# A change to a kernel

A Trainium2 kernel in Tile. Each change is traced through the code before it is run; then its result is given, and at the end why.

## The inputs

From the reference program:

~~~python
D_MODEL = 1024
BATCH = 1
SEQ = 256
DEPTH = 1
CHUNK = 64
Q_BLOCK = 2 * CHUNK
HEAD_DIM = 64
N_FOX_HEADS = 8
N_SB_HEADS = 8
FOX_WIDTH = N_FOX_HEADS * HEAD_DIM
SB_WIDTH = N_SB_HEADS * HEAD_DIM
MIX_WIDTH = FOX_WIDTH + SB_WIDTH
IN_COLS = 3 * FOX_WIDTH + N_FOX_HEADS + 3 * SB_WIDTH
PEER_HEADS = 8
PEER_N_KEYS = 128
PEER_N_EXPERTS = PEER_N_KEYS * PEER_N_KEYS
PEER_TOPK = 16
PEER_D_KEY = 256
PEER_HALF = PEER_D_KEY // 2
PEER_TOKEN_BLOCK = 128
N_MOD = 6
EPS = 1e-6
DEPTH_2 = 2
N_EVEN = (DEPTH_2 + 1) // 2
N_ODD = DEPTH_2 // 2
DIFF_HEADS = 4
DIFF_QK_DIM = 64
DIFF_V_DIM = 2 * DIFF_QK_DIM
ATTN_Q_BLOCK = 128
MOBA_HEADS = 4
MOBA_HEAD_DIM = 128
MOBA_BLOCK = 256
MOBA_TOPK = 3
MOBA_Q_CHUNK = 64
DIFF_QK_W = DIFF_HEADS * 2 * DIFF_QK_DIM
DIFF_V_W = DIFF_HEADS * DIFF_V_DIM
MOBA_W = MOBA_HEADS * MOBA_HEAD_DIM
HY_IN_W = 2 * DIFF_QK_W + DIFF_V_W + 3 * MOBA_W
HY_MIX_W = DIFF_V_W + MOBA_W
GLA_HEADS = 4
GLA_K_W = D_MODEL // 2
GLA_V_W = D_MODEL
GLA_GATE_RANK = 16
def setup_inputs(seed=0):
    out = dict(first_inputs(seed))
    for name, value in second_inputs(seed + 1).items():
        if name != "x":
            out[name + "_2"] = value
    return out
def setup_inputs(seed=0):
    import zlib
    import numpy as np
    out = dict(_drawn_inputs(seed))
    spreads = {}
    factors = {'diff_lambda_2': 4.63, 'diff_subln_2': 8.0, 'gla_b_gate_2': 8.0, 'gla_norm_2': 8.0}
    for name, (base, spread) in spreads.items():
        noise = np.random.default_rng([zlib.crc32(name.encode()), seed]).standard_normal(out[name].shape)
        drawn = base * np.exp(spread * noise) if base else spread * noise
        out[name] = jnp.asarray(drawn.astype(out[name].dtype))
    for name, factor in factors.items():
        out[name] = (out[name] * factor).astype(out[name].dtype)
    return out
~~~

## The kernel

This version passes the check below. Parts that the changes do not touch are left out, as marked.

~~~python
import math
from contextlib import ExitStack
import concourse.bass as bass
from concourse import mybir
F32 = mybir.dt.float32
F32R = mybir.dt.float32r
BF16 = mybir.dt.bfloat16
U32 = mybir.dt.uint32
U8 = mybir.dt.uint8
AF = mybir.ActivationFunctionType
ALU = mybir.AluOpType
AX = mybir.AxisListType
P = 128
T = 256
D = 1024
KD = 8
NEG = -1e30
ALPHA = 4 ** 0.25
NH_RING = 19
NBIG = 13
_COLS = [("c", 8), ("b_ada", 48), ("g_mix", 8), ("g_ffn", 8), ("g_fox", 1), ("g_sb", 1), ("b_f", 1),
         ("b_gate", 4), ("gla_norm", 2), ("subln", 1), ("mg", 16), ("mb", 16), ("fg", 16), ("fb", 16), ("g_fin", 8)]
_CO = {}
# ... lines 24 to 27 left out
NCOLS = _o
_CC = [("ident", 128), ("foxm", 128), ("sbm", 128), ("negu", 128), ("ones", 128), ("nones", 128),
       ("iota", 128), ("iota16", 16), ("e8", 8)]
_KO = {}
# ... lines 32 to 35 left out
NCONST = _o
LEVELS = [64, 32, 16, 8, 4, 2, 1, 0]
class Kern:
    def __init__(self, nc, tc, A):
        self.nc, self.tc, self.A = nc, tc, A
        self.n = 0
        self.rr = 0
    def nm(self, s):
        self.n += 1
        return f"{s}_{self.n}"
    def t(self, pool, shape, dt=F32, tag=None, bufs=None):
        return pool.tile(shape, dt, name=self.nm(tag), tag=tag, **({} if bufs is None else {"bufs": bufs}))
    def pa(self):
        return self.t(self.psa, [P, 512], F32, "a")
    def pg(self):
        return self.t(self.psg, [P, 512], F32, "g")
    def pacc(self):
        return self.t(self.psc, [P, 512], F32, "acc")
    def tap(self, name, idx, ap):
        if name in self.A:
            self.nc.sync.dma_start(idx(self.A[name]), ap)
    def col(self, name, j=0, w=1):
        o, _ = _CO[name]
        return self.cols[:, o + j:o + j + w]
    def cst(self, name):
        o, w = _KO[name]
        return self.const[:, o:o + w]
    def load(self, src):
        raw = self.t(self.pw, [P, 1024], F32, "raw")
        self.nc.sync.dma_start(raw, src)
        return raw
    def split(self, raw, lo_eng=None):
        nc = self.nc
        hi = self.t(self.pw, [P, 1024], F32R, "wh")
        nc.scalar.copy(hi, raw)
        lo = self.t(self.pw, [P, 1024], F32R, "wl")
        if lo_eng is None:
            self.rr += 1
            lo_eng = nc.gpsimd if self.rr % 3 == 0 else nc.vector
        lo_eng.tensor_sub(lo, raw, hi.bitcast(F32))
        return hi, lo
    def wblock(self, src, lo_eng=None):
        return self.split(self.load(src), lo_eng)
    def mm3(self, out, L, R, start, stop):
        mm = self.nc.tensor.matmul
        mm(out, L[0], R[0], start=start, stop=False)
        mm(out, L[0], R[1], start=False, stop=False)
        mm(out, L[1], R[0], start=False, stop=stop)
    def feat(self, out, src, X, lo_eng=None):
        hi, lo = self.wblock(src, lo_eng)
        hv = hi.rearrange("p (k n) -> p k n", k=KD)
        lv = lo.rearrange("p (k n) -> p k n", k=KD)
        for k in range(KD):
            self.mm3(out, (hv[:, k, :], lv[:, k, :]), (X[0][:, k, :], X[1][:, k, :]), k == 0, k == KD - 1)
    def rows(self, acc, W, XT, first, last):
        mm = self.nc.tensor.matmul
        for tb in range(2):
            xh = XT[0][:, tb * P:(tb + 1) * P]
            xl = XT[1][:, tb * P:(tb + 1) * P]
            ops = [(xh, W[0]), (xh, W[1]), (xl, W[0])]
            for i, (x, w) in enumerate(ops):
                for hf in range(2):
                    mm(acc[tb][hf], x, w[:, hf * 512:(hf + 1) * 512],
                       start=first and i == 0, stop=last and i == 2)
    def token_major(self, srcs, X, lo_eng=None):
        acc = [[self.pacc() for _ in range(2)] for _ in range(2)]
        for k, s in enumerate(srcs):
            W = self.wblock(s, lo_eng)
            self.rows(acc, W, (X[0][:, k, :], X[1][:, k, :]), k == 0, k == len(srcs) - 1)
        return acc
    def rsqrt(self, v, n):
        nc = self.nc
        y = self.t(self.ps, [P, 8], F32, "rs_y")[:, :n]
        t = self.t(self.ps, [P, 8], F32, "rs_t")[:, :n]
        out = self.t(self.ps, [P, 8], F32, "rs_o")[:, :n]
        nc.scalar.activation(y, v, AF.Ln)
        nc.scalar.activation(y, y, AF.Exp, scale=-0.5)
        nc.vector.tensor_mul(t, y, v)
        nc.vector.scalar_tensor_tensor(t, t, -0.5, y, op0=ALU.mult, op1=ALU.mult)
        nc.vector.scalar_tensor_tensor(out, t, 1.5, y, op0=ALU.add, op1=ALU.mult)
        return out
    def transpose_split(self, xs, a, b=None):
        nc = self.nc
        hi = self.t(self.px, [P, KD, T], F32R, "xh")
        lo = self.t(self.px, [P, KD, T], F32R, "xl")
        ident = self.cst("ident")
        for kk in range(0, KD, 2):
            tp = self.pg()
            for j in range(2):
                for tb in range(2):
                    nc.tensor.transpose(tp[:, j * T + tb * P:j * T + (tb + 1) * P],
                                        xs[tb][:, (kk + j) * P:(kk + j + 1) * P], ident)
            for j in range(2):
                k = kk + j
                f = self.t(self.ps, [P, T], F32, "xf")
                src = tp[:, j * T:(j + 1) * T]
                if b is None:
                    nc.vector.tensor_scalar(f, src, a(k), None, op0=ALU.mult)
                else:
                    nc.vector.tensor_scalar(f, src, a(k), b(k), op0=ALU.mult, op1=ALU.add)
                nc.scalar.copy(hi[:, k, :], f)
                nc.vector.tensor_sub(lo[:, k, :], f, hi[:, k, :].bitcast(F32))
        return hi, lo
    def rms_rows(self, x, eps, out):
        nc = self.nc
        sq = self.t(self.ps, [P, D], BF16, "junk", bufs=1)
        ss = self.t(self.ps, [P, 1], F32, "ss")
        nc.scalar.activation(sq, x, AF.Square, accum_out=ss)
        v = self.t(self.ps, [P, 1], F32, "v")
        nc.vector.tensor_scalar(v, ss, 1.0 / D, eps, op0=ALU.mult, op1=ALU.add)
        r = self.rsqrt(v, 1)
        nc.vector.tensor_scalar(out, x, r, None, op0=ALU.mult)
    def bcast_row(self, src):
        b = self.t(self.pe, [P, D], F32, "bc", bufs=2)
        self.nc.sync.dma_start(b, src.to_broadcast([P, D]))
        return b
    def run(self, upto=99):
        nc, tc = self.nc, self.tc
        PS = bass.MemoryType.PSUM
        with ExitStack() as es:
            pool = lambda n, bufs, **k: es.enter_context(tc.tile_pool(name=n, bufs=bufs, **k))
            self.pc = pool("pc", 1)
            self.pw = pool("pw", 3)
            self.px = pool("px", 1)
            self.pr = pool("pr", 2)
            self.ps = pool("ps", 2)
            self.psa = pool("psa", 2, space=PS)
            self.psg = pool("psg", 2, space=PS)
            self.psc = pool("psc", 4, space=PS)
            self.pd = pool("pd", 1, space=bass.MemoryType.DRAM)
            self.setup()
            with tc.tile_pool(name="pe", bufs=1) as self.pe:
                self.first_mix()
            if upto < 2:
                return
            with tc.tile_pool(name="pp", bufs=1) as self.pe:
                self.peer()
            if upto < 3:
                return
            with tc.tile_pool(name="p2", bufs=1) as self.pe:
                self.hybrid()
                if upto < 4:
                    return
                self.ffn(0)
                if upto < 5:
                    return
                self.gla()
                if upto < 6:
                    return
                self.ffn(1)
    def load(self, src):
        raw = self.t(self.pw, [P, 1024], F32, "raw", bufs=4)
        self.nc.sync.dma_start(raw, src)
        return raw
    def setup(self):
        nc, A = self.nc, self.A
        self.cols = self.t(self.pc, [P, NCOLS], F32, "cols")
        nc.sync.dma_start(self.cols, A["cols"])
        self.const = self.t(self.pc, [P, NCONST], F32, "const")
        nc.sync.dma_start(self.const, A["const"])
        self.x = []
        for tb in range(2):
            x = self.t(self.pr, [P, D], F32, "xr")
            nc.sync.dma_start(x, A["x"][tb * P:(tb + 1) * P, :])
            self.x.append(x)
        self.identb = self.t(self.pc, [P, P], BF16, "identb")
        self.foxmb = self.t(self.pc, [P, P], BF16, "foxmb")
        self.sbmb = self.t(self.pc, [P, P], BF16, "sbmb")
    def mod_acc(self, j):
        nc = self.nc
        acc = self.t(self.pe, [P, 1024], F32, "macc", bufs=2)
        for k in range(KD):
            w = self.load(self.A["w_ada"][k * P:(k + 1) * P, j * 1024:(j + 1) * 1024])
            if k == 0:
                nc.vector.tensor_scalar(acc, w, self.cs[:, k:k + 1], None, op0=ALU.mult)
            else:
                nc.vector.scalar_tensor_tensor(acc, w, self.cs[:, k:k + 1], acc, op0=ALU.mult, op1=ALU.add)
        return acc
    def mod_cols(self, acc, ps, o):
        for m in range(8):
            self.nc.tensor.matmul(ps[:, o + m:o + m + 1], acc[:, m * P:(m + 1) * P], self.cst("ones")[:, 0:1],
                                  start=True, stop=True)
    def mod_affine(self, j, g):
        nc = self.nc
        a = self.t(self.pc, [P, 8], F32, f"a{j}")
        b = self.t(self.pc, [P, 8], F32, f"b{j}")
        sh = self.mod_acc(j)
        ps = self.pg()
        self.mod_cols(sh, ps, 0)
        nc.vector.tensor_tensor(b, ps[:, 0:8], self.col("b_ada", 8 * j, 8), ALU.add)
        sc = self.mod_acc(j + 1)
        self.mod_cols(sc, ps, 8)
        nc.vector.scalar_tensor_tensor(a, ps[:, 8:16], 1.0, self.col("b_ada", 8 * j + 8, 8), op0=ALU.add, op1=ALU.add)
        nc.vector.tensor_mul(a, a, self.col(g, 0, 8))
        return a, b
    def mod_bcast(self, j, tag):
        nc = self.nc
        out = self.t(self.pc if tag == "gt2" else self.pe, [P, 1024], F32, tag)
        br = self.bcast_row(self.A["b_ada"][0:1, j * 1024:(j + 1) * 1024])
        acc = self.mod_acc(j)
        for hf in range(2):
            ps = self.pg()
            nc.tensor.matmul(ps, self.cst("ones"), acc[:, hf * 512:(hf + 1) * 512], start=True, stop=True)
            nc.vector.tensor_tensor(out[:, hf * 512:(hf + 1) * 512], ps, br[:, hf * 512:(hf + 1) * 512], ALU.add)
        return out
    def first_mix(self):
        nc, A = self.nc, self.A
        self.cs = self.t(self.pc, [P, 8], F32, "cs")
        nc.scalar.activation(self.cs, self.col("c", 0, 8), AF.Silu)
        xn = []
        for tb in range(2):
            o = self.t(self.pe, [P, D], F32, "xn", bufs=2)
            self.rms_rows(self.x[tb], 1e-6, o)
            xn.append(o)
        nc.vector.tensor_copy(self.identb, self.cst("ident"))
        nc.vector.tensor_copy(self.foxmb, self.cst("foxm"))
        nc.vector.tensor_copy(self.sbmb, self.cst("sbm"))
        a, b = self.mod_affine(0, "g_mix")
        X = self.transpose_split(xn, lambda k: a[:, k:k + 1], lambda k: b[:, k:k + 1])
        def ft(i, scale=None):
            ps = self.pa()
            self.feat(ps[:, :T], A["w_in_f"][i], X)
            o = self.t(self.pe, [P, T], F32, "qk", bufs=10)
            if scale is None:
                nc.scalar.copy(o, ps[:, :T])
            else:
                nc.scalar.mul(o, ps[:, :T], scale)
            return o
        ps = self.pa()
        self.feat(ps[:, :T], A["w_in_f"][16], X)
        z = self.t(self.pe, [8, T], F32, "fz")
        nc.vector.tensor_scalar(z, ps[0:8, :T], self.col("b_f")[0:8], None, op0=ALU.add)
        l = self.t(self.pe, [8, T], F32, "fl")
        nc.scalar.activation(l, z, AF.Abs)
        nc.scalar.activation(l, l, AF.Exp, scale=-1.0)
        nc.scalar.activation(l, l, AF.Ln, bias=1.0)
        lf = self.t(self.pe, [8, T], F32, "lf")
        nc.vector.scalar_tensor_tensor(lf, z, 0.0, l, op0=ALU.min, op1=ALU.subtract)
        Fc = self.t(self.pe, [8, T], F32, "Fc")
        nF = self.t(self.pe, [8, T], F32, "nF")
        nc.vector.tensor_tensor_scan(Fc, self.cst("ones")[0:8, 0:1].to_broadcast([8, T]), lf, 0.0, ALU.mult, ALU.add)
        nc.vector.tensor_scalar(nF, Fc, -1.0, None, op0=ALU.mult)
        self.tap("d_lf", lambda o: o, Fc)
        fq, fk = ft(0, 0.125), ft(1)
        vacc = self.token_major([A["w_in_v"][k] for k in range(KD)], X)
        V = []
        for tb in range(2):
            v = self.t(self.pe, [P, D], F32, "V", bufs=2)
            for hf in range(2):
                (nc.vector.tensor_copy if hf else nc.scalar.copy)(v[:, hf * 512:(hf + 1) * 512], vacc[tb][hf])
            V.append(v)
        of = [self.pacc() for _ in range(2)]
        ob = [self.pacc() for _ in range(2)]
        S = self.t(self.pe, [P, 2, 8], F32, "S")
        later = []
        for i in range(4):
            if i:
                fq, fk = ft(4 * i, 0.125), ft(4 * i + 1)
            for j in range(2):
                self.fox_head(2 * i + j, fq, fk, V, Fc, nF, of, S)
            sq, sk = ft(4 * i + 2, 0.125), ft(4 * i + 3)
            for j in range(2):
                self.sb_head(2 * i + j, sq, sk, V, ob)
            if i == 0:
                gt1 = self.mod_bcast(2, "gt1")
            if i == 1:
                a2, b2 = self.mod_affine(3, "g_ffn")
            if i == 2:
                self.gt2 = self.mod_bcast(5, "gt2")
        R = self.t(self.pe, [P, 2, 8], F32, "R")
        nc.vector.reciprocal(R, S)
        mixed = [self.t(self.pe, [P, D], F32, "xn", bufs=2) for _ in range(2)]
        for tb in range(2):
            self.head_norm(of[tb], 8, 64, 1e-6, mixed[tb][:, 0:512], r=R[:, tb, :])
            self.head_norm(ob[tb], 8, 64, 1e-6, mixed[tb][:, 512:1024])
        Y = self.transpose_split(mixed, lambda k: self.col("g_fox" if k < 4 else "g_sb"))
        acc = self.token_major([A["w_out"][k * P:(k + 1) * P, :] for k in range(KD)], Y)
        xn = []
        for tb in range(2):
            x1 = self.x[tb]
            for hf in range(2):
                sl = slice(hf * 512, (hf + 1) * 512)
                m = self.t(self.pe, [P, 512], F32, "m512", bufs=2)
                nc.vector.tensor_tensor(m, acc[tb][hf], gt1[:, sl], ALU.mult)
                nc.vector.tensor_tensor(x1[:, sl], m, self.x[tb][:, sl], ALU.add)
            self.tap("d_x1", lambda o: o[tb * P:(tb + 1) * P, :], x1)
            o = self.t(self.pe, [P, D], F32, "xn", bufs=2)
            self.rms_rows(x1, 1e-6, o)
            xn.append(o)
        self.X2 = self.transpose_split(xn, lambda k: a2[:, k:k + 1], lambda k: b2[:, k:k + 1])
    def head_norm(self, o, nh, dh, eps, out, r=None):
        nc = self.nc
        sq = self.t(self.pe, [P, 512], F32, "m512", bufs=2)
        nc.scalar.activation(sq, o, AF.Square)
        ss = self.t(self.ps, [P, 8], F32, "hss")[:, :nh]
        nc.vector.tensor_reduce(ss, sq.rearrange("p (h d) -> p h d", h=nh), AX.X, ALU.add)
        v = self.t(self.ps, [P, 8], F32, "hv")[:, :nh]
        if r is not None:
            nc.vector.tensor_mul(ss, ss, r)
            nc.vector.tensor_mul(ss, ss, r)
        nc.vector.tensor_scalar(v, ss, 1.0 / dh, eps, op0=ALU.mult, op1=ALU.add)
        f = self.rsqrt(v, nh)
        if r is not None:
            g = self.t(self.ps, [P, 8], F32, "hg")[:, :nh]
            nc.vector.tensor_mul(g, f, r)
            f = g
        if out is not None:
            nc.vector.tensor_tensor(out.rearrange("p (h d) -> p h d", h=nh), o.rearrange("p (h d) -> p h d", h=nh),
                                    f.unsqueeze(2).to_broadcast([P, nh, dh]), ALU.mult)
        return f
    def softmax_rows(self, L, sums, scale=1.0):
        nc = self.nc
        nm = self.t(self.ps, [P, 2], F32, "nm", bufs=4)
        nc.vector.tensor_reduce(nm[:, 0:1], L[:, 0:128], AX.X, ALU.max, negate=True)
        nc.vector.tensor_reduce(nm[:, 1:2], L[:, 128:384], AX.X, ALU.max, negate=True)
        if scale != 1.0:
            nc.vector.tensor_scalar(nm, nm, scale, None, op0=ALU.mult)
        p = self.t(self.pe, [P, 384], F32, "prob", bufs=4)
        nc.scalar.activation(p[:, 0:128], L[:, 0:128], AF.Exp, bias=nm[:, 0:1], scale=scale, accum_out=sums[0])
        nc.scalar.activation(p[:, 128:384], L[:, 128:384], AF.Exp, bias=nm[:, 1:2], scale=scale, accum_out=sums[1])
        return p
    def probs_t(self, p):
        nc = self.nc
        tp = self.pg()
        for i in range(3):
            nc.tensor.transpose(tp[:, i * P:(i + 1) * P], p[:, i * P:(i + 1) * P], self.cst("ident"))
        pt = self.t(self.pe, [P, 384], F32, "probt", bufs=3)
        nc.vector.tensor_copy(pt, tp[:, 0:384])
        return pt
    def av(self, o, pt, V, c0, w, o0, first):
        mm = self.nc.tensor.matmul
        kw = dict(skip_group_check=True)
        mm(o[0][:, o0:o0 + w], pt[:, 0:128], V[0][:, c0:c0 + w], start=first, stop=True, **kw)
        mm(o[1][:, o0:o0 + w], pt[:, 128:256], V[0][:, c0:c0 + w], start=first, stop=False, **kw)
        mm(o[1][:, o0:o0 + w], pt[:, 256:384], V[1][:, c0:c0 + w], start=False, stop=True, **kw)
    def causal_mask(self, L):
        mm = self.nc.tensor.matmul
        mm(L[:, 0:128], self.identb, self.foxmb, start=False, stop=True, skip_group_check=True)
        mm(L[:, 256:384], self.identb, self.foxmb, start=False, stop=True, skip_group_check=True)
    def fox_head(self, h, fq, fk, V, Fc, nF, of, S):
# ... lines 376 to 379 left out
        L = self.pa()
        kw = dict(skip_group_check=True)
        mm(L[:, 0:128], q[:, 0:128], k[:, 0:128], start=True, stop=False, **kw)
        mm(L[:, 128:384], q[:, 128:256], k, start=False, stop=False, **kw)
        mm(L[:, 0:128], Fc[:, 0:128], e.to_broadcast([8, 128]), start=False, stop=False, **kw)
        mm(L[:, 0:128], e.to_broadcast([8, 128]), nF[:, 0:128], start=False, stop=False, **kw)
        mm(L[:, 128:384], Fc[:, 128:256], e.to_broadcast([8, 256]), start=False, stop=False, **kw)
        mm(L[:, 128:384], e.to_broadcast([8, 128]), nF, start=False, stop=False, **kw)
        self.causal_mask(L)
        p = self.softmax_rows(L, (S[:, 0, h:h + 1], S[:, 1, h:h + 1]))
        self.av(of, self.probs_t(p), V, 64 * h, 64, 64 * h, h == 0)
    def sb_head(self, h, sq, sk, V, ob):
        nc = self.nc
        mm = nc.tensor.matmul
        kw = dict(skip_group_check=True)
        p0 = 64 * (h % 2)
        q, k = sq[p0:p0 + 64], sk[p0:p0 + 64]
        Z = self.pa()
        mm(Z[:, 0:256], k[:, 0:128], q, start=True, stop=False, **kw)
        mm(Z[:, 256:384], k[:, 128:256], q[:, 128:256], start=False, stop=False, **kw)
        mm(Z[:, 0:128], self.identb, self.sbmb, start=False, stop=False, **kw)
        mm(Z[:, 256:384], self.identb, self.sbmb, start=False, stop=False, **kw)
        z = Z[:, 0:384]
        l = self.t(self.pe, [P, 384], F32, "sbl", bufs=3)
        nc.scalar.activation(l, z, AF.Abs)
        nc.scalar.activation(l, l, AF.Exp, scale=-1.0)
        nc.scalar.activation(l, l, AF.Ln, bias=1.0)
        L = self.t(self.pe, [P, 384], F32, "sbL", bufs=3)
        nc.vector.scalar_tensor_tensor(L, z, 0.0, l, op0=ALU.max, op1=ALU.add)
        mm(Z[:, 0:256], self.cst("negu"), L[:, 0:256], start=False, stop=False, **kw)
        mm(Z[:, 256:384], self.cst("negu"), L[:, 256:384], start=False, stop=True, **kw)
        mm(Z[:, 128:256], self.cst("nones"), L[:, 256:384], start=False, stop=True, **kw)
        a = self.t(self.pe, [P, 384], F32, "prob", bufs=4)
        nc.scalar.activation(a, z, AF.Exp)
        self.av(ob, a, V, 512 + 64 * h, 64, 64 * h, h == 0)
    def top16(self, src, vals, idx):
        nc = self.nc
        w = self.t(self.pe, [P, 256], F32, "w1", bufs=8)[:, :src.shape[1]]
        nc.vector.max(vals[:, 0:8], src)
        nc.vector.max_index(idx[:, 0:8], vals[:, 0:8], src)
        nc.vector.match_replace(w, vals[:, 0:8], src, NEG)
        nc.vector.max(vals[:, 8:16], w)
        nc.vector.max_index(idx[:, 8:16], vals[:, 8:16], w)
    def route(self, h, tb, q, keys, tv, I):
        nc = self.nc
        ps = self.pg()
# ... lines 426 to 429 left out
        sc = self.t(self.pe, [P, 256], F32, "w1", bufs=8)
        nc.scalar.copy(sc, ps[:, 0:256])
        hv = self.t(self.pe, [P, 2, 16], F32, "hv2", bufs=2)
        hx = self.t(self.pe, [P, 2, 16], U32, "hx", bufs=2)
        for p in range(2):
            self.top16(sc[:, p * P:(p + 1) * P], hv[:, p, :], hx[:, p, :])
        cand = self.t(self.pe, [P, 16, 16], F32, "w1", bufs=8)
        nc.vector.tensor_tensor(cand, hv[:, 0, :].unsqueeze(2).to_broadcast([P, 16, 16]),
                                hv[:, 1, :].unsqueeze(1).to_broadcast([P, 16, 16]), ALU.add)
        tp = self.t(self.pe, [P, 16], U32, "tp", bufs=2)
        self.top16(cand.rearrange("p a b -> p (a b)"), tv[:, h, :], tp)
# ... lines 441 to 444 left out
        for p in range(2):
            m = self.t(self.pe, [P, 16, 16], F32, "w1", bufs=8)
            nc.vector.tensor_tensor(m, io.unsqueeze(1).to_broadcast([P, 16, 16]),
                                    pos[:, p, :].unsqueeze(2).to_broadcast([P, 16, 16]), ALU.is_equal)
            nc.vector.tensor_tensor(m, m, hx[:, p, :].unsqueeze(1).to_broadcast([P, 16, 16]), ALU.mult)
            nc.vector.tensor_reduce(I[p][:, h * 16:(h + 1) * 16], m, AX.X, ALU.add)
    def gates(self, tv, I):
        nc = self.nc
        e = self.t(self.pe, [P, 8, 16], F32, "ge", bufs=2)
        nc.vector.tensor_tensor(e, tv, tv[:, :, 0:1].to_broadcast([P, 8, 16]), ALU.subtract)
        nc.scalar.activation(e, e, AF.Exp)
        s = self.t(self.pe, [P, 8], F32, "gsum", bufs=2)
        nc.vector.tensor_reduce(s, e, AX.X, ALU.add)
        nc.vector.reciprocal(s, s)
        nc.vector.tensor_tensor(e, e, s.unsqueeze(2).to_broadcast([P, 8, 16]), ALU.mult)
        ps = self.pg()
        for n, src in enumerate((I[0], I[1], e.rearrange("p a b -> p (a b)"))):
            nc.tensor.transpose(ps[:, n * P:(n + 1) * P], src, self.cst("ident"))
        T3 = self.t(self.pe, [P, 3, P], F32, "T3", bufs=2)
        nc.scalar.copy(T3.rearrange("p a b -> p (a b)"), ps[:, 0:384])
        g2 = self.t(self.pe, [P, 2, P], F32R, "g2", bufs=2)
        nc.scalar.copy(g2[:, 0, :], T3[:, 2, :])
        nc.vector.tensor_sub(g2[:, 1, :], T3[:, 2, :], g2[:, 0, :].bitcast(F32))
        return T3, g2
    def spread(self, tb, T3, g2, Gd):
        nc = self.nc
        io = self.cst("iota")
        for tg in range(8):
            st = self.t(self.pe, [P, P, 16], F32, "gs", bufs=3)
            for b4 in range(4):
                ps = self.pacc()
                t0 = tg * 16 + b4 * 4
                o2 = self.t(self.pe, [P, 4, P], F32R, "o2", bufs=2)
                nc.vector.tensor_tensor(o2, io.unsqueeze(1).to_broadcast([P, 4, P]),
                                        T3[:, 1, t0:t0 + 4].unsqueeze(2).to_broadcast([P, 4, P]), ALU.is_equal)
                for tt in range(4):
                    t = t0 + tt
                    o1 = self.t(self.pe, [P, 2, P], F32R, "o1", bufs=4)
                    nc.vector.scalar_tensor_tensor(o1, io.unsqueeze(1).to_broadcast([P, 2, P]), T3[:, 0, t:t + 1],
                                                   g2[:, :, t:t + 1].bitcast(F32).to_broadcast([P, 2, P]),
                                                   op0=ALU.is_equal, op1=ALU.mult)
                    sl = ps[:, tt * P:(tt + 1) * P]
                    nc.tensor.matmul(sl, o2[:, tt, :], o1[:, 0, :], start=True, stop=False)
                    nc.tensor.matmul(sl, o2[:, tt, :], o1[:, 1, :], start=False, stop=True)
                nc.scalar.copy(st[:, :, b4 * 4:b4 * 4 + 4].rearrange("p i t -> p t i"),
                               ps.rearrange("p (t i) -> p t i", t=4))
            nc.sync.dma_start(Gd[tb * 8 + tg], st.rearrange("p i t -> p (i t)"))
    def peer(self):
        nc, A = self.nc, self.A
        X = self.X2
        kt = self.t(self.pe, [P, 2048], F32, "gs", bufs=3)
        nc.sync.dma_start(kt, A["keys"])
        keys = [kt[:, 0:1024], kt[:, 1024:2048]]
        Gd = self.t(self.pd, [16, P, 2048], F32, "Gd")
        tv = [self.t(self.pe, [P, 8, 16], F32, "tv", bufs=2) for _ in range(2)]
        I = [[self.t(self.pe, [P, P], F32, f"I{p}", bufs=2) for p in range(2)] for _ in range(2)]
        for h in range(8):
            q = []
            for p in range(2):
                ps = self.pa()
                self.feat(ps[:, :T], A["w_query"][2 * h + p], X, nc.gpsimd)
                o = self.t(self.pe, [P, T], F32, "qr", bufs=3)
                nc.scalar.copy(o, ps[:, :T])
                q.append(o)
            for tb in range(2):
                self.route(h, tb, q, keys, tv[tb], I[tb])
        for tb in range(2):
            T3, g2 = self.gates(tv[tb], I[tb])
            self.spread(tb, T3, g2, Gd)
        NG = P // 4
        Hs = {}
        def down(g):
            H = self.t(self.pe, [P, 4, T], F32, "H", bufs=NH_RING)
            Hs[g] = H
            for j in range(2):
                ps = self.pa()
                for n in range(2):
                    self.feat(ps[:, n * T:(n + 1) * T], A["down"][4 * g + 2 * j + n], X,
                              nc.gpsimd if g < NH_RING or n else nc.vector)
                nc.scalar.activation(H[:, 2 * j:2 * j + 2, :].rearrange("p a b -> p (a b)"), ps, AF.Gelu)
        acc = [[None] * 2 for _ in range(2)]
        Gt = {}
        def up(g):
            H = Hs.pop(g)
            if g % 2 == 0:
                G = self.t(self.pe, [P, 16, 8, 16], F32, "gs", bufs=3)
                nc.sync.dma_start(G.rearrange("p g i t -> p g (i t)"),
                                  Gd[:, :, g * 64:g * 64 + 128].rearrange("g p n -> p g n"))
                Gt[0] = G
            G = Gt[0]
            for j in range(4):
                e = 4 * g + j
                W = self.wblock(A["up"][e], nc.gpsimd if g >= NG - NH_RING and j % 2 else nc.vector)
                a = self.t(self.pe, [P, T], F32, "w1", bufs=8)
                nc.vector.tensor_tensor(a.rearrange("p (g t) -> p g t", g=16),
                                        H[:, j, :].rearrange("p (g t) -> p g t", g=16), G[:, :, e % 8, :], ALU.mult)
                ah = self.t(self.pe, [P, T], F32R, "w1", bufs=8)
                al = self.t(self.pe, [P, T], F32R, "w1", bufs=8)
                nc.scalar.copy(ah, a)
                nc.vector.tensor_sub(al, a, ah.bitcast(F32))
                if e == 0:
                    for tb in range(2):
                        for hf in range(2):
                            acc[tb][hf] = self.pacc()
                self.rows(acc, W, (ah, al), e == 0, e == P - 1)
        for g in range(NH_RING):
            down(g)
        for g in range(NG):
            up(g)
            if g + NH_RING < NG:
                down(g + NH_RING)
        gf = self.t(self.pe, [P, D], F32, "H", bufs=NH_RING)
        nc.sync.dma_start(gf, A["g_final"].to_broadcast([P, D]))
        xn = []
        for tb in range(2):
            y = self.t(self.pe, [P, D], F32, "H", bufs=NH_RING)
            for hf in range(2):
                sl = slice(hf * 512, (hf + 1) * 512)
                nc.vector.tensor_tensor(y[:, sl], acc[tb][hf], self.gt2[:, sl], ALU.mult)
                nc.vector.tensor_tensor(y[:, sl], y[:, sl], self.x[tb][:, sl], ALU.add)
            o = self.t(self.pe, [P, D], F32, "H", bufs=NH_RING)
            self.rms_rows(y, 1e-6, o)
            x2 = self.x[tb]
            nc.gpsimd.tensor_tensor(x2, o, gf, ALU.mult)
            xn.append(o)
            self.tap("d_x2", lambda o: o[tb * P:(tb + 1) * P, :], x2)
        self.X3 = self.transpose_split(xn, lambda k: self.col("g_fin", k))
    def residual_norm(self, acc, n, l, final=False):
        nc = self.nc
        rg, rb = (2 * n) * 2 + l, (2 * n + 1) * 2 + l
        g = self.bcast_row(self.A["ln_rows"][rg:rg + 1, :])
        b = self.bcast_row(self.A["ln_rows"][rb:rb + 1, :])
        xs = []
        for tb in range(2):
            y = self.t(self.pe, [P, D], F32, "y", bufs=2)
            st = self.t(self.ps, [P, 2, 6], F32, "bn")
            for hf in range(2):
                sl = slice(hf * 512, (hf + 1) * 512)
                nc.vector.scalar_tensor_tensor(y[:, sl], self.x[tb][:, sl], ALPHA, acc[tb][hf], op0=ALU.mult, op1=ALU.add)
                nc.vector.bn_stats(st[:, hf, :], y[:, sl])
            mv = self.t(self.ps, [P, 2], F32, "mv")
            nc.vector.bn_aggr(mv, st)
            v = self.t(self.ps, [P, 1], F32, "v")
            nc.vector.tensor_scalar(v, mv[:, 1:2], 1e-5, None, op0=ALU.add)
            r = self.rsqrt(v, 1)
            xh = self.t(self.pe, [P, D], F32, "xhat", bufs=2)
            nc.vector.tensor_scalar(xh, y, mv[:, 0:1], r, op0=ALU.subtract, op1=ALU.mult)
            xs.append(xh)
        X = None
        if not final:
            gc, bc = ("mg", "mb") if n == 0 else ("fg", "fb")
            X = self.transpose_split(xs, lambda k: self.col(gc, 8 * l + k), lambda k: self.col(bc, 8 * l + k))
        for tb in range(2):
            x = self.x[tb]
            eng = nc.vector if final else nc.gpsimd
            eng.tensor_tensor(x, xs[tb], g, ALU.mult)
            eng.tensor_tensor(x, x, b, ALU.add)
            self.tap(("d_xm" if n == 0 else "d_xf") + str(l), lambda o: o[tb * P:(tb + 1) * P, :], x)
            if final:
                nc.sync.dma_start(self.A["out"][0, tb * P:(tb + 1) * P, :], x)
        return X
    def values(self, srcs, X):
        nc = self.nc
        acc = self.token_major(srcs, X)
        V = []
        for tb in range(2):
            v = self.t(self.pe, [P, D], F32, "V", bufs=2)
            for hf in range(2):
                (nc.vector.tensor_copy if hf else nc.scalar.copy)(v[:, hf * 512:(hf + 1) * 512], acc[tb][hf])
            V.append(v)
        return V
    def rope(self, n, X, tab):
        nc = self.nc
        ps = self.pa()
        for r in range(2):
            self.feat(ps[:, r * T:(r + 1) * T], self.A["hy_f"][n + r], X)
        src = ps.rearrange("p (r t) -> p r t", r=2)
        cs = self.t(self.pe, [P, 2, 2, T], F32, "big", bufs=NBIG)
        for s in range(2):
            nc.vector.tensor_tensor(cs[:, s], src, tab[s].unsqueeze(1).to_broadcast([P, 2, T]), ALU.mult)
        c, s = cs[:, 0], cs[:, 1]
        o = self.t(self.pe, [P, 2, T], F32, "big", bufs=NBIG)
        nc.gpsimd.tensor_tensor(o[:, 0, :], c[:, 0, :], s[:, 1, :], ALU.subtract)
        nc.gpsimd.tensor_tensor(o[:, 1, :], c[:, 1, :], s[:, 0, :], ALU.add)
        return o
    def rope_logits(self, q, k, p0, w):
        mm = self.nc.tensor.matmul
        L = self.pa()
        kw = dict(skip_group_check=True)
        q, k = q[p0:p0 + w], k[p0:p0 + w]
        for r in range(2):
            mm(L[:, 0:128], q[:, r, 0:128], k[:, r, 0:128], start=r == 0, stop=False, **kw)
            mm(L[:, 128:384], q[:, r, 128:256], k[:, r, :], start=False, stop=False, **kw)
        self.causal_mask(L)
        return L
    def hybrid(self):
        nc, A = self.nc, self.A
        X = self.X3
        tab = self.t(self.pe, [P, 4, T], F32, "big", bufs=NBIG)
        nc.sync.dma_start(tab.rearrange("p a t -> p (a t)"), A["rope"])
        lm = self.t(self.pe, [P, 4, 64], F32, "lam")
        nc.sync.dma_start(lm.rearrange("p a t -> p (a t)"), A["lam"].to_broadcast([P, 256]))
        pr = self.t(self.pe, [P, 2, 64], F32, "lamp")
        lmv = lm.rearrange("p (a b) d -> p a b d", b=2)
# ... lines 649 to 652 left out
        lam = self.t(self.pe, [P, 1], F32, "lam1")
        nc.vector.scalar_tensor_tensor(lam, ls[:, 0:1], 0.8 - 0.6 * math.exp(0.0), ls[:, 1:2], op0=ALU.add, op1=ALU.subtract)
        td, tm = (tab[:, 0, :], tab[:, 1, :]), (tab[:, 2, :], tab[:, 3, :])
        V = None
        od = om = None
        S = self.t(self.pe, [P, 2, 4], F32, "S")
        for n in range(2):
            q, k = self.rope(4 * n, X, td), self.rope(4 * n + 2, X, td)
            if n == 0:
                V = self.values([A["hy_v"][kk] for kk in range(KD)], X)
# ... lines 663 to 666 left out
        for n in range(2):
            q, k = self.rope(8 + 4 * n, X, tm), self.rope(8 + 4 * n + 2, X, tm)
            for hh in range(2):
                h = 2 * n + hh
                L = self.rope_logits(q, k, 64 * hh, 64)
                p = self.softmax_rows(L, (S[:, 0, h:h + 1], S[:, 1, h:h + 1]), scale=128 ** -0.5)
                self.av(om, self.probs_t(p), V, 512 + 128 * h, 128, 128 * h, h == 0)
        R = self.t(self.pe, [P, 2, 4], F32, "R")
# ... lines 675 to 678 left out
        for tb in range(2):
            self.head_norm(od[tb], 4, 128, 1e-5, mixed[tb][:, 0:512])
            nc.vector.tensor_tensor(mixed[tb][:, 512:1024].rearrange("p (h d) -> p h d", h=4),
                                    om[tb].rearrange("p (h d) -> p h d", h=4),
                                    R[:, tb, :].unsqueeze(2).to_broadcast([P, 4, 128]), ALU.mult)
        Y = self.transpose_split(mixed, lambda k: sub if k < 4 else self.cst("ones")[:, 0:1])
        acc = self.token_major([A["hy_out"][k * P:(k + 1) * P, :] for k in range(KD)], Y)
        self.X4 = self.residual_norm(acc, 0, 0)
    def diff_head(self, h, q, k, V, lam, od):
        nc = self.nc
        ps, rs = [], []
        for m in range(2):
            L = self.rope_logits(q, k, 32 * ((2 * h + m) % 4), 32)
            s = self.t(self.pe, [P, 2], F32, "dsum", bufs=4)
            ps.append(self.softmax_rows(L, (s[:, 0:1], s[:, 1:2]), scale=0.125))
            nc.vector.reciprocal(s, s)
            rs.append(s)
        nc.vector.tensor_scalar(rs[1], rs[1], lam, None, op0=ALU.mult)
        w = self.t(self.pe, [P, 384], F32, "prob", bufs=4)
        for qt, sl in ((0, slice(0, 128)), (1, slice(128, 384))):
            nc.vector.tensor_scalar(ps[1][:, sl], ps[1][:, sl], rs[1][:, qt:qt + 1], None, op0=ALU.mult)
            nc.vector.scalar_tensor_tensor(w[:, sl], ps[0][:, sl], rs[0][:, qt:qt + 1], ps[1][:, sl],
                                           op0=ALU.mult, op1=ALU.subtract)
        self.av(od, self.probs_t(w), V, 128 * h, 128, 128 * h, h == 0)
    def ffn(self, l):
        nc, A = self.nc, self.A
        X = self.X4
        acc = [[self.pacc() for _ in range(2)] for _ in range(2)]
        NF = 32
        def up(f):
            ps = self.pa()
            self.feat(ps[:, :T], A[f"w1_{l}"][f], X)
            r = self.t(self.pe, [P, T], F32, "fr", bufs=2)
            nc.scalar.activation(r, ps[:, :T], AF.Relu)
            s = self.t(self.pe, [P, T], F32, "fs", bufs=2)
            nc.vector.tensor_tensor(s, r, r, ALU.mult)
            hi = self.t(self.pe, [P, T], F32R, "fh", bufs=3)
            lo = self.t(self.pe, [P, T], F32R, "fl2", bufs=3)
            nc.scalar.copy(hi, s)
            nc.vector.tensor_sub(lo, s, hi.bitcast(F32))
            return hi, lo
        cur = up(0)
        for f in range(NF):
            nxt = up(f + 1) if f + 1 < NF else None
            W = self.wblock(A[f"w2_{l}"][f])
            self.rows(acc, W, cur, f == 0, f == NF - 1)
            cur = nxt
        self.X4 = self.residual_norm(acc, 1, l, final=l == 1)
    def gla(self):
        nc, A = self.nc, self.A
        mm = nc.tensor.matmul
        X = self.X4
        B4 = lambda tag, bufs=1: self.t(self.pe, [P, 8, P], F32, "big", bufs=NBIG)
        masks = self.t(self.pe, [P, 8, P], U8, "masks")
        mf = self.t(self.pe, [P, 1024], F32, "y", bufs=2)
        nc.sync.dma_start(mf, A["masks"])
        nc.gpsimd.tensor_copy(masks.rearrange("p a b -> p (a b)"), mf)
        gup = self.t(self.pe, [16, 512], F32, "gup")
        nc.sync.dma_start(gup, A["gla_up"])
        on = B4("segs")
        nc.gpsimd.memset(on, 1.0)
        nc.gpsimd.memset(on[:, :, 0:1], 0.0)
        ps = self.pa()
        self.feat(ps[:, :T], A["gla_f"][0], X)
        lr = self.t(self.pe, [16, T], F32, "lr")
        nc.scalar.copy(lr, ps[0:16, :T])
        z, l = B4("gz"), B4("gl_")
        for h in range(4):
            ps = self.pg()
            mm(ps[:, :T], gup[:, h * P:(h + 1) * P], lr, start=True, stop=True)
            nc.scalar.activation(z[:, 2 * h:2 * h + 2, :].rearrange("p a b -> p (a b)"), ps[:, :T], AF.Identity,
                                 bias=self.col("b_gate", h))
        nc.scalar.activation(l, z, AF.Abs)
        nc.scalar.activation(l, l, AF.Exp, scale=-1.0)
        nc.scalar.activation(l, l, AF.Ln, bias=1.0)
        nc.vector.scalar_tensor_tensor(z, z, 0.0, l, op0=ALU.min, op1=ALU.subtract)
        b = B4("gb")
        flat = lambda t: t.rearrange("p a b -> p (a b)")
        nc.vector.tensor_tensor_scan(flat(b), flat(on), flat(z), 0.0, ALU.mult, ALU.add)
        q, k = B4("gq"), B4("gk")
        for n in range(8):
            ps = self.pa()
            self.feat(ps[:, :T], A["gla_f"][1 + n], X)
            if n < 4:
                nc.scalar.mul(flat(q[:, 2 * n:2 * n + 2, :]), ps[:, :T], 128 ** -0.5)
            else:
                nc.scalar.copy(flat(k[:, 2 * n - 8:2 * n - 6, :]), ps[:, :T])
        V = self.values([A["gla_v"][kk] for kk in range(KD)], X)
        att = B4("att")
        nc.gpsimd.memset(att, 0.0)
        qx = [B4("qx", 2) for _ in range(2)]
        kx = [B4("kx", 2) for _ in range(2)]
        for t in qx + kx:
            nc.gpsimd.memset(t, 0.0)
        for n, s in enumerate(LEVELS):
            if s:
                E = B4("gE", 2)
                v = lambda t: flat(t).rearrange("p (c r s) -> p c r s", r=2, s=s)
                nb = 1024 // (2 * s)
                mid = v(b)[:, :, 0, s - 1:s].to_broadcast([P, nb, s])
                nc.gpsimd.tensor_tensor(v(E)[:, :, 0, :], mid, v(b)[:, :, 0, :], ALU.subtract)
                nc.gpsimd.tensor_tensor(v(E)[:, :, 1, :], v(b)[:, :, 1, :], mid, ALU.subtract)
                nc.scalar.activation(E, E, AF.Exp, scale=1.0 / 16.0)
                Q, K = qx[n % 2], kx[n % 2]
                nc.vector.tensor_tensor(v(Q)[:, :, 1, :], v(q)[:, :, 1, :], v(E)[:, :, 1, :], ALU.mult)
                nc.vector.tensor_tensor(v(K)[:, :, 0, :], v(k)[:, :, 0, :], v(E)[:, :, 0, :], ALU.mult)
            else:
                Q, K = q, k
            for hf in range(2):
                ps = self.pa()
                for u in range(4):
                    mm(ps[:, u * P:(u + 1) * P], K[:, 4 * hf + u, :], Q[:, 4 * hf + u, :], start=True, stop=True)
                nc.vector.copy_predicated(att[:, 4 * hf:4 * hf + 4, :],
                                          masks[:, n:n + 1, :].to_broadcast([P, 4, P]),
                                          ps.rearrange("p (u t) -> p u t", u=4))
        E = B4("gE", 2)
# ... lines 795 to 798 left out
        nc.scalar.activation(E, E, AF.Exp, scale=1.0 / 16.0)
# ... lines 800 to 802 left out
        ps = self.pa()
# ... lines 804 to 808 left out
        R = []
        for tb in range(2):
# ... lines 811 to 815 left out
        for tb in range(2):
# ... lines 817 to 830 left out
        Y = self.transpose_split(mixed, lambda kk: self.col("gla_norm", kk % 2))
        acc = self.token_major([A["gla_out"][kk * P:(kk + 1) * P, :] for kk in range(KD)], Y)
        self.X4 = self.residual_norm(acc, 0, 1)
def _constants():
# ... lines 835 to 837 left out
    def put(name, v):
        o, w = _KO[name]
        c[:, o:o + w] = v
# ... lines 841 to 859 left out
    def rope(dim):
        inv = (1.0 / (10000.0 ** (np.arange(0, dim, 2, dtype=np.float32) / np.float32(dim)))).astype(np.float32)
        ang = (np.arange(T, dtype=np.float32)[:, None] * inv[None, :]).astype(np.float32)
        rep = P // (dim // 2)
        return [np.tile(f(ang).astype(np.float32).T, (rep, 1)) for f in (np.cos, np.sin)]
    tables = np.concatenate(rope(64) + rope(128), axis=1)
    return {"const": c, "masks": masks.reshape(P, -1), "rope": np.ascontiguousarray(tables, dtype=np.float32)}
def _layout(i):
    import numpy as np
    i = {k: np.asarray(v) for k, v in i.items()}
    def col(v):
        return np.reshape(v, (-1, P)).T
    def pad(v, n):
        return np.concatenate([v, np.zeros((v.shape[0], n - v.shape[1]), v.dtype)], axis=1)
    def feat(w):
        n = w.shape[1] // P
        return np.ascontiguousarray(w.reshape(KD, P, n, P).transpose(2, 1, 0, 3)).reshape(n, P, KD * P)
    def rows(w):
        return np.ascontiguousarray(w).reshape(-1, P, w.shape[1])
    a = {"x": i["x"][0]}
    vec = {
        "c": col(i["c"][0]), "b_ada": col(i["b_ada"][0]), "g_mix": col(i["g_norm_mix"][0]),
        "g_ffn": col(i["g_norm_ffn"][0]), "g_fox": np.tile(i["g_out_fox"][0], 2)[:, None],
        "g_sb": np.tile(i["g_out_sb"][0], 2)[:, None],
# ... lines 884 to 911 left out
    def halves(t, dim):
        v = t.reshape(D, -1, 2, dim // 2)
        per = P // (dim // 2)
        return [v[:, n:n + per, r, :].reshape(D, P) for n in range(0, v.shape[1], per) for r in range(2)]
# ... lines 916 to 935 left out
_OUTS = [((1, T, D), "float32")]
def kernel(**inputs):
# ... lines 938 to 944 left out
    for name, a in _layout(inputs).items():
        a = _np.ascontiguousarray(a)
        arrays[f"in_{name}_dram"] = a
        args[name] = nc.dram_tensor(f"in_{name}_dram", a.shape, _mybir.dt.from_np(a.dtype), kind="ExternalInput").ap()
    for i, (shape, dtype) in enumerate(_OUTS):
        dt = _mybir.dt.from_np(_np.dtype(dtype))
        args["out"] = nc.dram_tensor(f"out_{i}_dram", shape, dt, kind="ExternalOutput").ap()
# ... lines 952 to 956 left out
~~~

## The check

Each version is built for the chip and then run in the instruction-level simulator with its race detector on. The run must end, and the outputs must be finite and agree with the reference within bounds. A version can fail by a data race, a semaphore race, a deadlock, NaN or inf, wrong values, a read of memory that it has not written, or a refusal by the build. The simulator fills memory that was never written with NaN and refuses most reads of bytes that still belong to an earlier tile. Tile gives a tile its slot at its first write; tiles of one tag take their slots in the order in which the code first writes them, while other ready work may be reordered; a deadlock over slots is found when the kernel is built. The race detector takes semaphore waits and drains, with what follows from them, as order. Queue order serves between TensorE's matmuls and transposes, except in the row-tile case below; on another engine it does not order a compute instruction's write after an earlier compute instruction's read, whatever the distance. It also counts as data races, when nothing orders them, two engines on one PSUM bank and 32-partition quadrant, reads included; two matmuls from different row tiles of one tiling mode into one bank and quadrant; and two Pool instructions in which different Q7 cores both read or both write the same 16 partitions, the cores being counted from each operand's start partition. A wait on an engine's compute instruction covers its earlier compute instructions. Most reads of SBUF or PSUM bytes last written under another tensor's name are refused, padding included.

## Change 1, to the kernel above

~~~diff
--- before.py
+++ after.py
@@ -127,14 +127,17 @@
                                         xs[tb][:, (kk + j) * P:(kk + j + 1) * P], ident)
             for j in range(2):
                 k = kk + j
-                f = self.t(self.ps, [P, T], F32, "xf")
                 src = tp[:, j * T:(j + 1) * T]
                 if b is None:
-                    nc.vector.tensor_scalar(f, src, a(k), None, op0=ALU.mult)
+                    nc.scalar.mul(hi[:, k, :], src, a(k))
+                    nc.vector.scalar_tensor_tensor(lo[:, k, :], src, a(k), hi[:, k, :].bitcast(F32),
+                                                   op0=ALU.mult, op1=ALU.subtract)
                 else:
+                    f = self.t(self.ps, [P, T], F32, "xf", bufs=3)
+                    nc.scalar.activation(hi[:, k, :], src, AF.Identity, scale=a(k), bias=b(k))
                     nc.vector.tensor_scalar(f, src, a(k), b(k), op0=ALU.mult, op1=ALU.add)
-                nc.scalar.copy(hi[:, k, :], f)
-                nc.vector.tensor_sub(lo[:, k, :], f, hi[:, k, :].bitcast(F32))
+                    eng = nc.gpsimd if k % 3 == 1 else nc.vector
+                    eng.tensor_sub(lo[:, k, :], f, hi[:, k, :].bitcast(F32))
         return hi, lo
     def rms_rows(self, x, eps, out):
         nc = self.nc
@@ -201,9 +204,9 @@
         self.identb = self.t(self.pc, [P, P], BF16, "identb")
         self.foxmb = self.t(self.pc, [P, P], BF16, "foxmb")
         self.sbmb = self.t(self.pc, [P, P], BF16, "sbmb")
-    def mod_acc(self, j):
-        nc = self.nc
-        acc = self.t(self.pe, [P, 1024], F32, "macc", bufs=2)
+    def mod_acc(self, j, tag="macc", bufs=4):
+        nc = self.nc
+        acc = self.t(self.pe, [P, 1024], F32, tag, bufs=bufs)
         for k in range(KD):
             w = self.load(self.A["w_ada"][k * P:(k + 1) * P, j * 1024:(j + 1) * 1024])
             if k == 0:
@@ -228,11 +231,12 @@
         nc.vector.scalar_tensor_tensor(a, ps[:, 8:16], 1.0, self.col("b_ada", 8 * j + 8, 8), op0=ALU.add, op1=ALU.add)
         nc.vector.tensor_mul(a, a, self.col(g, 0, 8))
         return a, b
-    def mod_bcast(self, j, tag):
-        nc = self.nc
-        out = self.t(self.pc if tag == "gt2" else self.pe, [P, 1024], F32, tag)
-        br = self.bcast_row(self.A["b_ada"][0:1, j * 1024:(j + 1) * 1024])
-        acc = self.mod_acc(j)
+    def mod_bcast(self, j, tag, atag="macc", bufs=None):
+        nc = self.nc
+        out = self.t(self.pe, [P, 1024], F32, tag, bufs=bufs)
+        br = self.t(self.pe, [P, 1024], F32, atag, bufs=bufs)
+        nc.sync.dma_start(br, self.A["b_ada"][0:1, j * 1024:(j + 1) * 1024].to_broadcast([P, D]))
+        acc = self.mod_acc(j, atag, bufs)
         for hf in range(2):
             ps = self.pg()
             nc.tensor.matmul(ps, self.cst("ones"), acc[:, hf * 512:(hf + 1) * 512], start=True, stop=True)
@@ -296,12 +300,9 @@
             sq, sk = ft(4 * i + 2, 0.125), ft(4 * i + 3)
             for j in range(2):
                 self.sb_head(2 * i + j, sq, sk, V, ob)
-            if i == 0:
-                gt1 = self.mod_bcast(2, "gt1")
-            if i == 1:
-                a2, b2 = self.mod_affine(3, "g_ffn")
             if i == 2:
-                self.gt2 = self.mod_bcast(5, "gt2")
+                gt1 = self.mod_bcast(2, "macc", "macc", 4)
+        a2, b2 = self.mod_affine(3, "g_ffn")
         R = self.t(self.pe, [P, 2, 8], F32, "R")
         nc.vector.reciprocal(R, S)
         mixed = [self.t(self.pe, [P, D], F32, "xn", bufs=2) for _ in range(2)]
@@ -550,6 +551,8 @@
         for g in range(NH_RING):
             down(g)
         for g in range(NG):
+            if g == 8:
+                self.gt2 = self.mod_bcast(5, "H", "H", NH_RING)
             up(g)
             if g + NH_RING < NG:
                 down(g + NH_RING)
~~~

### Trace

**Step 1, the diff in order.**
- `transpose_split`: without `b`, ACT writes `hi` straight from PSUM, and one DVE `scalar_tensor_tensor` writes `lo`. With `b`, ACT writes `hi`, DVE writes `f` (tag "xf" in `ps`, 3 buffers), and Pool or DVE writes `lo`.
- `mod_acc`: takes a tag and a buffer count, default "macc" with 4 buffers instead of 2.
- `mod_bcast`: `out` comes from `self.pe` under the given tag. `br` and `acc` share `atag`. Tag "bc" is no longer used here, nor is pool `pc` for gt2.
- `first_mix`: gt1 is made at i == 2 in tag "macc". `mod_affine(3, ...)` follows the head loop. gt2 is gone from here.
- `peer`: at g == 8, ahead of `up(g)`, `self.gt2 = self.mod_bcast(5, "H", "H", NH_RING)`.

**Step 2, operands in `transpose_split`.** Is `nc.scalar.mul(hi[:, k, :], src, a(k))` legal? ACT may read PSUM and takes a [P,1] scale, and the output is in SBUF. The DVE form has one tensor input in PSUM (`src`) and one in SBUF (`hi`), within the limit of one PSUM tensor input. Pool's `tensor_sub` touches only `f`, `hi` and `lo`, all SBUF. ACT and DVE both read bank `tp`; each pair on that bank gets a wait from Tile's bank tracking. All operands are legal.

**Step 3, values there.** ACT's fused multiply-add and DVE's multiply then add may differ in the last bit. Does that spoil the split? `lo` is `f - hi` with the actual `hi`, so hi + lo restores `f` up to `lo`'s rounding. Without `b`, `lo` is `src*a - hi`, the same result. Values stay sound.

**Step 4, "macc" in `first_mix`, 4 slots.** `mod_affine(0)` takes sh and sc and frees both after `mod_cols`. At i == 2 the first writes are br (DMA), acc (DVE), then out (after a matmul): three slots. out is gt1 and lives on to the `m` products. br and acc end with out's second half. `mod_affine(3)` then takes sh and sc: at most gt1, br, acc and sh overlap, and sc waits for br or acc, whose readers come earlier in the code. The ring turns without a cycle. gt1's readers come later, and no later "macc" tile needs its slot.

**Step 5, space.** In the first pool "macc" grows by 2 × 4 KiB, while "gt1" (4 KiB) and "bc" (8 KiB) go. `pc` loses 4 KiB for gt2, and "xf" grows by 1 KiB. The total falls in each phase. A [P,1024] F32 tile is 4,096 bytes, the same as `H`'s [P,4,T], so tag "H" keeps its slot size.

**Step 6, occupancy of "H" at g == 8.** `NH_RING` is 19 and NG = 128 // 4 = 32. Before the loop, `down(0)` to `down(18)` fill 19 slots. Trip g = 0 runs `up(0)`, the last reader of H0, then `down(19)`. Trip g = 7 runs `up(7)` and `down(26)`. On entering trip 8 the live tiles are H8 to H26, exactly 19. No slot is free when `mod_bcast` comes, and it stands before `up(8)`, the only reader of H8.

**Step 7, does that alone block?** Other ready work may be reordered, so `up(8)` could read H8 ahead of br's DMA. Its H reads are `H[:, j, :]` times `G` into `a`, tag "w1" with 8 buffers. The question is whether enough of `up(8)` and `up(9)` can run early. The first writes in "H" are br, then acc, then gt2, then H27. acc therefore needs a second slot, from H9.

**Step 8, the "raw" ring.** `mod_acc` loads eight tiles by `w = self.load(...)`, tag "raw", `bufs=4`, and these precede the loads of `up(8)` in the code. Loads k = 0 to 3 can fill all four slots. Each is read only by an instruction that writes `acc`: `nc.vector.tensor_scalar(acc, w, ...)` at k == 0, then the accumulations. Without a slot for acc none of the four is released. The first weight load of `up(8)` is the ninth in order and cannot take a slot. Hence `W` for e = 32 does not exist, and `self.rows(acc, W, (ah, al), ...)` cannot run.

**Step 9, the "w1" ring without `rows`.** Trip j = 0 takes a, ah and al; a is released once al is made, leaving 2 held. After j = 1, 4 are held, and after j = 2, 6. At j = 3, a is the seventh and ah the eighth. This finishes the reads of H8, so its slot can go to br. al of j = 3 needs a ninth slot while its own input a is still held, and the six earlier ah/al tiles wait for matmuls that wait for `W`. No slot comes free.

**Step 10, H9.** Its first reader is `a` of `up(9)`, j = 0, a later "w1" tile than the blocked al. It cannot be written first, as tiles of one tag are first written in code order. H9 therefore stays live. Could H10 to H26 be released instead? Their readers come later still in "w1". Could br be released? Its only readers are the adds that write gt2, which need the matmul on acc.

**Step 11, the cycle.** acc waits for an H slot; that waits for `up(9)` to read H9; that waits for a "w1" slot; that waits for `rows` of `up(8)`; that waits for `W` and a "raw" slot; that waits for writes into acc. Every schedule keeping code order within a tag meets it. The spare "gs" buffers do not help, since G is no link of the chain, and neither do the two "g" PSUM buffers.

**Step 12, what would have followed.** gt2 would take one of 19 slots to the end. Its readers are in the final `y` loop, when no H tiles remain, so that part holds no fault. `self.cs` is in `pc` and still live in `peer`, and `br`'s source is an input. The removal of "bc" from `first_mix` leaves `residual_norm` with its own `bcast_row` in the later pool.

**Step 13, weighing.** The transpose, "macc" and space changes close. The insertion at g == 8 asks for three tiles from a full ring, while its own loads block the only work that could empty it beyond one slot. That is certain on every order the slot rule permits, and the forecast is that the build finds a deadlock over slots before any value is computed.

Verdict before the run: it deadlocks (chance of passing: 4 in 100).

### Result

The version deadlocked.

~~~text
DeadlockException: Deadlock detected!
Tile gs_1913_9695 (needed by I-9696, InstDMACopy from kernel.py::532) is waiting for a slot of tag 'gs' of pool 'pp' (bufs=3); all of that tag's slots are held by gs_1691_8488, gs_1770_8932, gs_1849_9376.
Tile w1_1715_8571 (needed by I-8573, InstTensorTensor from kernel.py::545) is waiting for a slot of tag 'w1' of pool 'pp' (bufs=8); all of that tag's slots are held by w1_1696_8498, w1_1697_8499, w1_1702_8522, w1_1703_8523, w1_1708_8546, w1_1709_8547, w1_1713_8568, w1_1714_8570.
Tile H_1680_8457 (needed by I-8460, InstTensorScalarPtr from kernel.py::213) is waiting for a slot of tag 'H' of pool 'pp' (bufs=19); all of that tag's slots are held by H_1208_5424, H_1223_5549, H_1238_5674, H_1253_5799, H_1268_5924, H_1283_6049, H_1298_6174, H_1313_6299, H_1328_6424, H_1343_6549, H_1387_6776, H_1426_6997, H_1466_7220, H_1505_7441, H_1545_7664, H_1584_7885, H_1624_8108, H_1663_8329, H_1679_8455.
Tile raw_1685_8470 (needed by I-8471, InstDMACopy from kernel.py::191) is waiting for a slot of tag 'raw' of pool 'pw' (bufs=4); all of that tag's slots are held by raw_1681_8458, raw_1682_8461, raw_1683_8464, raw_1684_8467.
If the tiles on a line above must be live at the same time, raise bufs= for their tag or give some of them another tag.
  line 955, in kernel: with _tile.TileContext(nc, schedule_with_timeline_sim=True) as tc:
~~~

## Trying a fix

Step 11 found this cycle: acc is `H_1680_8457`, while br, `H_1679_8455`, and 18 down tiles hold all 19 slots; `w1_1715_8571` and `raw_1685_8470` close it. A repair needs three H slots already released by earlier code, which g == 16 supplies.

~~~diff
--- before.py
+++ after.py
@@ -552,5 +552,5 @@
             down(g)
         for g in range(NG):
-            if g == 8:
+            if g == 16:
                 self.gt2 = self.mod_bcast(5, "H", "H", NH_RING)
             up(g)
~~~

The last `down` is `down(31)`, in trip 12. On entry to trip 16 only H16 to H31 are live, 16 of 19 slots, so br, acc and gt2 depend only on H13 to H15, whose readers precede them in the code. After that gt2 holds one slot, and the final tiles fit. No buffer is added. The remaining risk is a fault in the changed transpose or "macc" code that the deadlock hid. Chance of passing: 91 in 100.

The patched version passed the check.

The patch cures the fault for the check: the build and the run now end, though it was not run on a chip. The transpose and "macc" hunks passed only as part of the whole. It gives up the placement at trip 8. Three slots released by earlier code are enough, but a repair does not need them: once br and acc have slots, acc is written, its "raw" tiles are released, and gt2 may wait for a slot that the next `up` call frees. Another place to mend is the tag argument, taking the three tiles out of "H".

## Why change 1 failed

The deciding rule is stated with the check: tiles of one tag are first written in code order, so reordering cannot carry a later load or product past a blocked one. Before the change gt2 was made in `first_mix` from the tags "gt2", "bc" and "macc". The "H" ring in `peer` then held only `down` tiles until the loop ended, and no modulation load stood among the weight loads of `up`.

On a chip. The build stops while the instructions are being ordered, so no program exists and nothing reaches a chip.

The trace in hindsight. Steps 6 and 8 to 11 decided it, and the held slots in the message bear them out. With `br` in H8's slot, the message also settles the doubt of step 7 about how far `up(8)` can run early. The "gs" line stays outside the chain, as step 11 held: one slot belongs to the G of trips 8 and 9, and two to G tiles fetched ahead. The failing run stopped at the build and tested no value. The patched version keeps the transpose split, the "macc" ring and the "H" tag and passes, which agrees with steps 2 to 5 and 12, though it proves no hunk alone.

To carry over. When new tiles are put into a full ring inside a pipelined loop, count the live slots at that trip, then check whether the new code's own loads fill another tag that the ring's next reader needs first.
